# A change to a kernel

A Trainium2 kernel in Tile. Each change is traced through the code before it is run; then its result is given, and at the end why.

## The inputs

From the reference program:

~~~python
D_MODEL = 2048
BATCH = 1
SEQ = 256
DEPTH = 1
CTX_LEN = 256
GRID_W = 64
EPS = 1e-6
MLA_HEADS = 8
MLA_Q_RANK = 512
MLA_KV_RANK = 256
MLA_NOPE = 128
MLA_ROPE = 64
MLA_V = 128
MLA_SCALE = (MLA_NOPE + MLA_ROPE) ** -0.5
ROPE_BASE = 10000.0
Q_BLOCK = 128
DN_HEADS = 8
DN_DK = 128
DN_DV = 128
DN_QKV = DN_HEADS * (2 * DN_DK + DN_DV)
CONV_W = 5
CHUNK = 64
PEER_HEADS = 8
PEER_KEYS = 128
PEER_EXPERTS = PEER_KEYS * PEER_KEYS
PEER_QDIM = 256
PEER_TOPK = 16
PEER_BLOCK = 64
IN_SIZES = (MLA_Q_RANK, MLA_KV_RANK, MLA_ROPE, DN_QKV, DN_HEADS * DN_DV,
            DN_HEADS, DN_HEADS, DN_HEADS, DN_HEADS, D_MODEL, D_MODEL)
D_IN = sum(IN_SIZES)
IN_POINTS = tuple(int(p) for p in np.cumsum(IN_SIZES)[:-1])
kernel_name = 'hybrid_mla_gdn_peer_block'
_drawn_inputs = setup_inputs
def setup_inputs(seed: int = 0) -> dict:
    key = jax.random.key(seed)
    ks = jax.random.split(key, 26)
    f32 = jnp.float32
    L, D = DEPTH, D_MODEL
    def nrm(k, shape, scale=1.0):
        return jax.random.normal(k, shape, f32) * scale
    dt = jnp.exp(jax.random.uniform(ks[14], (L, 2, DN_HEADS), f32, math.log(1e-3), math.log(1e-1)))
    return {
        'x': nrm(ks[0], (BATCH, SEQ, D)),
        'c': nrm(ks[1], (BATCH, D)),
        'ctx': nrm(ks[2], (BATCH, CTX_LEN, D)),
        'c_ctx': nrm(ks[3], (D,)),
        'w_mod': nrm(ks[4], (L, D, 6 * D), 0.5 * D ** -0.5),
        'b_mod': nrm(ks[5], (L, 6 * D), 0.02),
        'norm1_w': 1.0 + nrm(ks[6], (L, D), 0.1),
        'w_in': nrm(ks[7], (L, D, D_IN), D ** -0.5),
        'mla_q_norm_w': 1.0 + nrm(ks[8], (L, MLA_Q_RANK), 0.1),
        'mla_kv_norm_w': 1.0 + nrm(ks[9], (L, MLA_KV_RANK), 0.1),
        'w_uq': nrm(ks[10], (L, MLA_Q_RANK, MLA_HEADS * (MLA_NOPE + MLA_ROPE)), MLA_Q_RANK ** -0.5),
        'w_ukv': nrm(ks[11], (L, MLA_KV_RANK, MLA_HEADS * (MLA_NOPE + MLA_V)), MLA_KV_RANK ** -0.5),
        'dn_conv_w': nrm(ks[12], (L, CONV_W, DN_QKV), CONV_W ** -0.5),
        'dn_a_log': jnp.log(jax.random.uniform(ks[13], (L, 2, DN_HEADS), f32, 1.0, 16.0)),
        'dn_dt_bias': dt + jnp.log(-jnp.expm1(-dt)),
        'dn_norm_w': 1.0 + nrm(ks[15], (L, DN_DV), 0.1),
        'w_branch_a': nrm(ks[16], (L, MLA_HEADS * MLA_V, D), (MLA_HEADS * MLA_V) ** -0.5),
        'w_branch_b': nrm(ks[17], (L, DN_HEADS * DN_DV, D), (DN_HEADS * DN_DV) ** -0.5),
        'w_out': nrm(ks[18], (L, D, D), D ** -0.5),
        'norm2_w': 1.0 + nrm(ks[19], (L, D), 0.1),
        'peer_w_q': nrm(ks[20], (L, D, PEER_HEADS * PEER_QDIM), D ** -0.5),
        'peer_sub_keys': nrm(ks[21], (L, 2, PEER_KEYS, PEER_QDIM // 2), (PEER_QDIM // 2) ** -0.5),
        'peer_u': nrm(ks[22], (L, PEER_EXPERTS, D), D ** -0.5),
        'peer_v': nrm(ks[23], (L, PEER_EXPERTS, D), PEER_HEADS ** -0.5),
        'final_norm_w': 1.0 + nrm(ks[24], (D,), 0.1),
    }
def setup_inputs(seed=0):
    import zlib
    import numpy as np
    out = dict(_drawn_inputs(seed))
    spreads = {}
    factors = {'ctx': 2.772,
     'b_mod': 3.751,
     'norm1_w': 2.863,
     'mla_q_norm_w': 8.0,
     'mla_kv_norm_w': 8.0,
     'w_uq': 3.422,
     'dn_a_log': 2.753,
     'dn_norm_w': 4.518,
     'norm2_w': 6.794,
     'peer_u': 2.672}
    for name, (base, spread) in spreads.items():
        noise = np.random.default_rng([zlib.crc32(name.encode()), seed]).standard_normal(out[name].shape)
        drawn = base * np.exp(spread * noise) if base else spread * noise
        out[name] = __import__('jax').numpy.asarray(drawn.astype(out[name].dtype))
    for name, factor in factors.items():
        out[name] = (out[name] * factor).astype(out[name].dtype)
    return out
~~~

## The kernel

This version passes the check below. Parts that the changes do not touch are left out, as marked.

~~~python
from contextlib import ExitStack
import numpy as np
import concourse.bass as bass
import concourse.tile as tile
from concourse import mybir
from concourse._compat import with_exitstack
F32 = mybir.dt.float32
F32R = mybir.dt.float32r
BF16 = mybir.dt.bfloat16
U32 = mybir.dt.uint32
AF = mybir.ActivationFunctionType
OP = mybir.AluOpType
AX = mybir.AxisListType
D = 2048
KB = 16
T = 256
TT = 512
NH = 8
EPS = 1e-6
MLA_SCALE = 192.0 ** -0.5
DK_SCALE = 128.0 ** -0.5
NEG = -1.0e30
CHUNKS = ((0, 2), (2, 6), (6, 10), (10, 14), (14, 16))
C_BMOD, C_N1, C_N2, C_QN, C_KVN, C_CONV, C_DNW, C_ALOG, C_DTB = 0, 96, 112, 128, 132, 134, 254, 255, 256
N_COL = 257
K_ID, K_IOTA, K_I16, K_PERSIST = 0, 128, 256, 272
A_PERM, A_DUPI, A_DUPP, A_COS, A_SIN, A_UF, A_UB, A_SEL = 0, 128, 256, 384, 640, 896, 1024, 1152
A_RM, N_CA = 1168, 1168 + 2 * 128
def shape_constants():
    i = np.arange(128)
    ck = np.zeros((128, K_PERSIST), np.float32)
    ck[:, K_ID:K_ID + 128] = np.eye(128)
    ck[:, K_IOTA:K_IOTA + 128] = i[None, :]
    ck[:, K_I16:K_I16 + 16] = np.arange(16)[None, :]
    ca = np.zeros((128, N_CA), np.float32)
    perm = np.zeros((128, 128), np.float32)
    for m in range(128):
        base, d = m // 32 * 32, m % 32
        if d < 16:
            perm[base + d + 16, m] = -1.0
        else:
            perm[base + d - 16, m] = 1.0
    ca[:, A_PERM:A_PERM + 128] = perm
# ... lines 44 to 51 left out
    for p in range(128):
        d = p % 64
        a = (ang_r if d < 32 else ang_c)[:, d % 16]
        ca[p, A_COS:A_COS + T] = np.cos(a)
        ca[p, A_SIN:A_SIN + T] = np.sin(a)
# ... lines 57 to 61 left out
    for d in range(2):
        low = i[None, :] < i[:, None] if d == 0 else i[None, :] > i[:, None]
        ca[:, A_RM + d * 128:A_RM + (d + 1) * 128] = np.where(low, np.float32(NEG), np.float32(0.0))
    return ck, ca
def win_order():
    r = np.arange
    tiles = {"misc": np.concatenate([r(768, 832), r(4928, 4944), np.full(16, -1), r(4944, 4960), np.full(16, -1)])}
    for h in range(8):
        tiles["q", h] = r(832 + h * 128, 832 + (h + 1) * 128)
# ... lines 71 to 75 left out
    for i in range(2):
        tiles["ckv", i] = r(512 + i * 128, 512 + (i + 1) * 128)
    for i in range(16):
        tiles["ga", i] = r(4960 + i * 128, 4960 + (i + 1) * 128)
        tiles["gb", i] = r(7008 + i * 128, 7008 + (i + 1) * 128)
    return tiles
WIN = win_order()
WIN_AT = {k: i for i, k in enumerate(WIN)}
def col_tiles(w, cols):
    k = w.shape[0] // 128
    c = np.concatenate(cols)
    g = np.take(w, np.maximum(c, 0), axis=1)
    if (c < 0).any():
        g[:, c < 0] = 0
    return np.ascontiguousarray(g.reshape(k, 128, len(cols), 128).transpose(2, 1, 0, 3))
def layout(x, c, ctx, c_ctx, w_mod, b_mod, norm1_w, w_in, mla_q_norm_w, mla_kv_norm_w, w_uq, w_ukv, dn_conv_w,
# ... lines 92 to 94 left out
    tok = np.concatenate([ctx[0], x[0]], axis=0)
    a["xT"] = np.ascontiguousarray(tok.reshape(TT, KB, 128).transpose(2, 1, 0))
    cc = np.zeros((128, KB, 32), np.float32)
    cc[:, :, 0] = c[0].reshape(KB, 128).T
    cc[:, :, 1] = c_ctx.reshape(KB, 128).T
    a["cc"] = cc
    a["crow"] = np.ascontiguousarray(c[0].reshape(1, D))
    wm = w_mod[0]
    w1 = wm[:, :2 * D].reshape(KB, 128, 2, D)
    for q, (k0, k1) in enumerate(CHUNKS):
        n = (k1 - k0) * 128
        g = 512 // n
        a["wmod1_%d" % q] = np.ascontiguousarray(
            w1[..., k0 * 128:k1 * 128].reshape(KB // g, g, 128, 2 * n).transpose(0, 2, 1, 3)).reshape(KB // g, 128, 1024)
    a["wmod2"] = np.ascontiguousarray(wm[:, 2 * D:].T.reshape(64, 128, D))
    cols = np.zeros((128, N_COL), np.float32)
# ... lines 111 to 138 left out
    a["subk"] = np.ascontiguousarray(peer_sub_keys[0].transpose(2, 0, 1))
    a["u"] = np.ascontiguousarray(peer_u[0].reshape(128, 128, KB, 128).transpose(1, 3, 2, 0)).reshape(128, 128, D)
    a["v"] = np.ascontiguousarray(peer_v[0])
    a["fnw"] = np.ascontiguousarray(final_norm_w.reshape(1, D))
# ... lines 143 to 145 left out
def tile_block(ctx: ExitStack, tc: tile.TileContext, I, out, dbg=None, upto=99):
    nc = tc.nc
    act, dve, pool, pe, sp = nc.scalar, nc.vector, nc.gpsimd, nc.tensor, nc.sync
    L, R = "left", "right"
    dbg = dbg or (lambda name, ap: None)
    def open_pool(name, bufs=1, side=None, space=None):
        st = ExitStack()
        kw = {}
        if side is not None:
            kw["side"] = side
        if space is not None:
            kw["space"] = space
        ctx.callback(st.close)
        return st.enter_context(tc.tile_pool(name=name, bufs=bufs, **kw)), st
    act.preload_act_table_set("natural_log_exp_and_others")
    kp, _ = open_pool("kp", side=L)
    st = {"extra": None}
    st["pool"], st["stack"] = open_pool("stream", side=L)
    dram, _ = open_pool("dram", space=bass.MemoryType.DRAM)
    ps_open = []
    def psum_pool(name):
        if ps_open:
            ps_open.pop()[1].close()
        ps_open.append(open_pool(name, space=bass.MemoryType.PSUM))
    def bank(tag, bufs):
        return ps_open[0][0].tile([128, 512], F32, name="ps_" + tag, tag=tag, bufs=bufs)
    def mm_ps():
        return bank("mm", 2)
    def d_ps():
        return bank("d", 3)
    def r_ps():
        return bank("r", 2)
    def o_ps():
        return bank("o", 1)
    def load_raw(src, n=1024):
        raw = st["pool"].tile([128, 1024], F32, name="raw", bufs=4)
        dst = raw[:, :n]
        if len(src.shape) == 3:
            dst = dst.rearrange("p (a b) -> p a b", a=src.shape[1])
        sp.dma_start(dst, src)
        return raw[:, :n]
    cnt = {"lo": 0}
    def split(raw):
        p, n = (st["extra"], 1) if st["extra"] is not None and cnt["lo"] % 5 == 4 else (st["pool"], 4)
        hi = p.tile([128, 512], F32R, name="hi", bufs=n)
        lo = p.tile([128, 512], F32R, name="lo", bufs=n)
        act.copy(hi, raw)
        cnt["lo"] += 1
        dve.tensor_tensor(lo, raw, hi.bitcast(F32), op=OP.subtract)
        return hi, lo
    def unit(src):
        raw = load_raw(src)
        return [split(raw[:, i:i + 512]) for i in range(0, raw.shape[-1], 512)]
    def mm3(o, lhs, rhs, start, stop, shared=False):
        lh, ll = lhs
        rh, rl = rhs
        pe.matmul(o, lh, rh, start=start, stop=False, skip_group_check=shared)
        pe.matmul(o, lh, rl, start=False, stop=False, skip_group_check=shared)
        pe.matmul(o, ll, rh, start=False, stop=stop, skip_group_check=shared)
    def blk(u, i):
        hi, lo = u[i // 4]
        i %= 4
        return hi[:, i * 128:(i + 1) * 128], lo[:, i * 128:(i + 1) * 128]
    ident = kp.tile([128, 128], F32, name="ck")
    sp.dma_start(ident, I["ck"][:, K_ID:K_ID + 128])
    cols = kp.tile([128, N_COL], F32, name="cols")
    sp.dma_start(cols, I["cols"])
    ones = kp.tile([128, 128], F32, name="ones")
    dve.memset(ones, 1.0)
    epsc = kp.tile([128, 1], F32, name="epsc")
    dve.memset(epsc, EPS)
    modc = kp.tile([128, 96], F32, name="modc")
    modx = kp.tile([128, 32], F32, name="modx")
    x1_d = dram.tile([2, 128, D], F32, name="x1_d")
    gate_d = dram.tile([32, 128, T], F32, name="gate_d")
    kr_d = dram.tile([128, TT], F32, name="kr_d")
    a_d = dram.tile([NH, 8, 128, 32], F32, name="a_d")
    q_d = dram.tile([NH, 8, 128, 32], F32, name="q_d")
    yb_d = dram.tile([128, NH, T], F32, name="yb_d")
    cq_d = dram.tile([128, 4, T], F32, name="cq_d")
    ckv_d = dram.tile([128, 2, TT], F32, name="ckv_d")
    def rstd_of(o, ss, n, tmp, newton):
        act.activation(o, ss, AF.Ln, bias=epsc, scale=1.0 / n)
        act.activation(o, o, AF.Exp, scale=-0.5)
        if newton:
            dve.tensor_scalar(tmp, ss, -0.5 / n, -0.5 * EPS, op0=OP.mult, op1=OP.add)
            dve.tensor_tensor(tmp, tmp, o, op=OP.mult)
            dve.tensor_tensor(tmp, tmp, o, op=OP.mult)
            dve.scalar_tensor_tensor(o, tmp, 1.5, o, op0=OP.add, op1=OP.mult)
    def sigmoid_of(o, x):
        act.activation(o, x, AF.Abs)
        act.activation(o, o, AF.Exp, scale=-1.0)
        act.activation(o, o, AF.Ln, bias=1.0)
        dve.scalar_tensor_tensor(o, x, 0.0, o, op0=OP.min, op1=OP.subtract)
        act.activation(o, o, AF.Exp)
    hp, st_h = open_pool("hp", side=R)
    h_hi = hp.tile([128, KB, TT], F32R, name="h_hi")
    h_lo = hp.tile([128, KB, TT], F32R, name="h_lo")
    p0, st_0 = open_pool("p0", side=L)
    cc = p0.tile([128, KB, 32], F32, name="cc")
    sp.dma_start(cc, I["cc"])
    sc_ = p0.tile([128, KB, 32], F32, name="sc_")
    sigmoid_of(sc_, cc)
    dve.tensor_tensor(sc_, sc_, cc, op=OP.mult)
    xT = p0.tile([128, KB, TT], F32, name="xT")
    psum_pool("ps1")
    selp = p0.tile([128, 2], F32, name="selp")
    for g in range(4):
        dve.tensor_copy(selp[32 * g:32 * g + 32, :], ident[32 * g:32 * g + 32, 32 * g:32 * g + 2])
    for k in range(0, KB, 4):
        sp.dma_start(xT[:, k:k + 4], I["xT"][:, k:k + 4])
    ssp = bank("mm", 2)
    for k in range(KB):
        sq = p0.tile([128, TT], F32, name="sq", bufs=2)
        act.activation(sq, xT[:, k], AF.Square)
        pe.matmul(ssp, ones, sq, start=k == 0, stop=k == KB - 1)
    rst = p0.tile([128, TT], F32, name="rst")
    tmp0 = p0.tile([128, TT], F32, name="hf", bufs=2)
    rstd_of(rst, ssp, D, tmp0, True)
    EARLY = (("misc",), (("k", 0),), (("v", 0),), (("ckv", 0),), (("ckv", 1),))
    early = {}
    wsc = p0.tile([128, 2, KB], F32, name="wsc")
    for k in range(KB):
        dve.tensor_tensor(xT[:, k], xT[:, k], rst, op=OP.mult)
    def mod_mm(q):
        n = (CHUNKS[q][1] - CHUNKS[q][0]) * 128
        g = 512 // n
        b = [bank("mm", 2) for _ in range(2 // g)]
        b = [b[i // g][:, i % g * n:i % g * n + n] for i in range(2)]
        for k in range(KB):
            if k % g == 0:
                raw = load_raw(I["wmod1_%d" % q][k // g])
            for i in range(2):
                m = (2 * k + (i ^ (k // 2 & 1))) % 4
                at = (k % g) * 2 * n + i * n
                pe.matmul(b[i][32 * m:32 * m + 32, :], sc_[:, k, :], raw[:, at:at + n],
                          start=k < 4 // g, stop=k >= KB - 4 // g, skip_group_check=True)
        return b
    def early_load(q):
        k0, k1 = CHUNKS[q]
        n = (k1 - k0) * 128
        wq_ = []
        for key in sum(EARLY, ()):
            raw = p0.tile([128, 512], F32, name="wraw", bufs=6)
            sp.dma_start(raw[:, :n], I["win"][WIN_AT[key], :, k0 * 128:k1 * 128])
            hi = p0.tile([128, 512], F32R, name="whi", bufs=7)
            lo = p0.tile([128, 512], F32R, name="wlo", bufs=7)
            act.copy(hi[:, :n], raw[:, :n])
            dve.tensor_tensor(lo[:, :n], raw[:, :n], hi[:, :n].bitcast(F32), op=OP.subtract)
            wq_.append((hi, lo))
        return wq_
    def h_part(q, b):
        k0, k1 = CHUNKS[q]
        nk = k1 - k0
        modp = o_ps()
        sb = p0.tile([128, 1024], F32, name="msb", bufs=2)
        for i in range(2):
            act.copy(sb[:, i * nk * 128:(i + 1) * nk * 128], b[i])
        for j in range(2 * nk):
            pe.matmul(modp[:, 2 * j:2 * j + 2], sb[:, j * 128:(j + 1) * 128], selp, start=True, stop=True)
        mv = modp[:, :4 * nk].rearrange("p (b r) -> p b r", r=2)
        for i in (1, 0):
            a, z = 16 * i + k0, 16 * i + k1
            dve.tensor_tensor(modc[:, a:z], mv[:, i * nk:(i + 1) * nk, 0], cols[:, C_BMOD + a:C_BMOD + z], op=OP.add)
            dve.tensor_tensor(modx[:, a:z], mv[:, i * nk:(i + 1) * nk, 1], cols[:, C_BMOD + a:C_BMOD + z], op=OP.add)
        for i, md in ((0, modx), (1, modc)):
            dve.scalar_tensor_tensor(wsc[:, i, k0:k1], md[:, 16 + k0:16 + k1], 1.0, cols[:, C_N1 + k0:C_N1 + k1],
                                     op0=OP.add, op1=OP.mult)
        for k in range(k0, k1):
            hf = p0.tile([128, TT], F32, name="hf", bufs=2)
            for i, md in ((0, modx), (1, modc)):
                sl = slice(i * T, (i + 1) * T)
                act.activation(hf[:, sl], xT[:, k, sl], AF.Identity, bias=md[:, k:k + 1], scale=wsc[:, i, k:k + 1])
            dve.tensor_copy(h_hi[:, k], hf)
            dve.tensor_tensor(h_lo[:, k], hf, h_hi[:, k].bitcast(F32), op=OP.subtract)
    def early_mm(q, wq_):
        k0, k1 = CHUNKS[q]
        it = iter(wq_)
        for keys in EARLY:
            if q == 0:
                o = (d_ps, d_ps, d_ps, r_ps, r_ps)[EARLY.index(keys)]()
                for i, key in enumerate(keys):
                    early[key] = o[:, i * T:i * T + T] if len(keys) > 1 else o
            for i, key in enumerate(keys):
                n = early[key].shape[-1]
                u = next(it)
                for kk in range(k0, k1):
                    s = slice((kk - k0) * 128, (kk - k0 + 1) * 128)
                    mm3(early[key], (u[0][:, s], u[1][:, s]), (h_hi[:, kk, TT - n:], h_lo[:, kk, TT - n:]),
                        kk == 0 and i == 0, kk == 15 and i == len(keys) - 1, len(keys) > 1)
    def silu_row(i):
        x = load_raw(I["crow"][:, i * 1024:(i + 1) * 1024].to_broadcast([128, 1024]))
        t = st["pool"].tile([128, 1024], F32, name="raw", bufs=4)
        sigmoid_of(t, x)
        dve.tensor_tensor(crow, x, t, op=OP.mult)
    b = mod_mm(0)
    for q in range(len(CHUNKS)):
        us = early_load(q)
        h_part(q, b)
        if q < len(CHUNKS) - 1:
            b = mod_mm(q + 1)
        early_mm(q, us)
# ... lines 348 to 353 left out
    macc = kp.tile([128, 64, 2], F32, name="macc")
    mod_todo = [(m, i) for i in range(2) for m in range(64)]
    def mod_unit(n=1):
        for _ in range(n):
# ... lines 358 to 360 left out
            if (m, i) == (0, 1):
                silu_row(1)
            raw = load_raw(I["wmod2"][m, :, i * 1024:(i + 1) * 1024])
            dve.scalar_tensor_tensor(raw, raw, 1.0, crow, op0=OP.mult, op1=OP.mult,
                                     accum_out=macc[:, m, i:i + 1])
            if not mod_todo:
                dve.tensor_tensor(modc[:, 32:96], macc[:, :, 0], macc[:, :, 1], op=OP.add)
                dve.tensor_tensor(modc[:, 32:96], modc[:, 32:96], cols[:, C_BMOD + 32:C_BMOD + 96], op=OP.add)
    def win_tile(key, n):
        if key in early:
            return early.pop(key)[:, :n]
        o = mm_ps()
        for i in range(2):
            u = unit(I["win"][WIN_AT[key], :, i * 1024:(i + 1) * 1024])
            mod_unit(3 if n == TT else i)
            for k in range(8):
                kk = i * 8 + k
                mm3(o[:, :n], blk(u, k), (h_hi[:, kk, TT - n:], h_lo[:, kk, TT - n:]), kk == 0, kk == 15)
        return o[:, :n]
    dn, st_dn = open_pool("dn", side=L)
    st["extra"] = dn
    crow = dn.tile([128, 1024], F32, name="crow")
    silu_row(0)
    ka = dn.tile([128, A_RM - A_UF], F32, name="ka")
    pool.dma_start(ka, I["ca"][:, A_UF:A_RM])
    masks = dn.tile([128, 2, 128], BF16, name="masks")
    o1 = win_tile(("ga", 0), T)
    o2 = win_tile(("gb", 0), T)
    raw = load_raw(I["ca"][:, A_RM:A_RM + 256], 256)
    act.copy(masks, raw.rearrange("p (a b) -> p a b", a=2))
    rc = load_raw(I["ca"][:, A_DUPI:A_UF], A_UF - A_DUPI)
    xb = dn.tile([128, 2, 4, 128], F32, name="xb")
    pool.memset(xb, 0.0)
    wz = dn.tile([128, 2, 2, 4, 128], F32, name="wz")
    pool.memset(wz, 0.0)
    identb = dn.tile([128, 128], BF16, name="identb")
    dve.tensor_copy(identb, ident)
    sel = dn.tile([128, 16], F32R, name="sel")
    dve.tensor_copy(sel, ka[:, A_SEL - A_UF:A_SEL - A_UF + 16])
    PRE = {}
    def preconv(kind, h, n):
        s = n // T
        o = win_tile((kind, h), n)
        pre = dn.tile([128, 2, T + 4], F32, name="pre", bufs=3)
        pool.memset(pre[:, :s, 0:2], 0.0)
        pool.memset(pre[:, :s, T + 2:T + 4], 0.0)
        act.copy(pre[:, :s, 2:T + 2], o.rearrange("p (s t) -> p s t", s=s))
        PRE[kind, h] = pre
    def spill(o, dst, sigmoid):
        n = o.shape[-1]
        for i in range(0, n, T):
            g = dn.tile([128, T], F32, name="gst", bufs=2)
            if sigmoid:
                sigmoid_of(g, o[:, i:i + T])
            else:
                act.copy(g, o[:, i:i + T])
            act.dma_start(dst[..., i:i + T], g)
    fills = [(k, i) for i in range(1, 16) for k in ("ga", "gb")] + [("cq", i) for i in range(4)]
    def fill(n):
        for k, i in fills[:n]:
            if k == "cq":
                spill(win_tile((k, i), T), cq_d[:, i], False)
            else:
                spill(win_tile((k, i), T), gate_d[2 * i + (k == "gb")], True)
        del fills[:n]
    F0, F1, FL = 1, 3, (2, 2, 3, 3, 4, 4, 6, 6)
    o = win_tile("misc", TT)
    mis = dn.tile([128, TT], F32, name="acc", bufs=2)
    act.copy(mis[0:64], o[0:64])
    abm = dn.tile([128, TT], F32, name="sgm", bufs=2)
    ab2 = dn.tile([128, TT], F32, name="sgm", bufs=2)
    dtb = cols[64:96, C_DTB:C_DTB + 1]
    nea = dn.tile([128, 1], F32, name="nea")
    act.activation(nea[64:96], cols[64:96, C_ALOG:C_ALOG + 1], AF.Exp)
    dve.tensor_scalar(nea[64:96], nea[64:96], -1.0, None, op0=OP.mult)
    act.activation(abm[64:96], o[64:96], AF.Abs, bias=dtb)
    act.activation(abm[64:96], abm[64:96], AF.Exp, scale=-1.0)
    act.activation(abm[64:96], abm[64:96], AF.Ln, bias=1.0)
    act.activation(ab2[64:96], o[64:96], AF.Relu, bias=dtb)
    dve.tensor_tensor(abm[64:96], abm[64:96], ab2[64:96], op=OP.add)
    dve.tensor_scalar(abm[64:96], abm[64:96], nea[64:96], None, op0=OP.mult)
    sigmoid_of(abm[96:128], o[96:128])
    cos, sin = rc[:, A_COS - A_DUPI:A_COS - A_DUPI + T], rc[:, A_SIN - A_DUPI:A_SIN - A_DUPI + T]
    pk = d_ps()
    pe.matmul(pk, rc[0:64, 0:128], mis[0:64, :], start=True, stop=True)
    pk2 = d_ps()
    pe.matmul(pk2[:, :T], rc[0:64, A_DUPP - A_DUPI:A_DUPP - A_DUPI + 128], mis[0:64, T:], start=True, stop=True)
    krs = dn.tile([128, TT], F32, name="acc", bufs=2)
    rt = dn.tile([128, T], F32, name="gst", bufs=2)
    act.copy(krs[:, :T], pk[:, :T])
    dve.tensor_tensor(rt, pk2[:, :T], sin, op=OP.mult)
    dve.tensor_tensor(krs[:, T:], pk[:, T:], cos, op=OP.mult)
    dve.tensor_tensor(krs[:, T:], krs[:, T:], rt, op=OP.add)
    act.dma_start(kr_d, krs)
    for kind in "kv":
        preconv(kind, 0, T if kind == "q" else TT)
    spill(o1, gate_d[0], True)
    spill(o2, gate_d[1], True)
    ck2 = [win_tile(("ckv", i), TT) for i in range(2)]
    sq2 = [dn.tile([128, TT], F32, name="sgm", bufs=2) for _ in range(2)]
    for i in range(2):
        act.activation(sq2[i], ck2[i], AF.Square)
    dve.tensor_tensor(sq2[0], sq2[0], sq2[1], op=OP.add)
    pn = o_ps()
    pe.matmul(pn, ones, sq2[0], start=True, stop=True)
    rsn = dn.tile([128, TT], F32, name="sgm", bufs=2)
    rstd_of(rsn, pn, 256, sq2[1], True)
    for i in range(2):
        for j in range(2):
            g = dn.tile([128, T], F32, name="gst", bufs=2)
            sl = slice(j * T, (j + 1) * T)
            dve.scalar_tensor_tensor(g, ck2[i][:, sl], cols[:, C_KVN + i:C_KVN + i + 1], rsn[:, sl],
                                     op0=OP.mult, op1=OP.mult)
            act.dma_start(ckv_d[:, i, sl], g)
    fill(F0)
    pt = d_ps()
    for c in range(4):
        pe.transpose(pt[:, c * 64:(c + 1) * 64], abm[64:128, c * 128:(c + 1) * 128], ident[64:128, 64:128])
    abT = dn.tile([128, 4, 64], F32, name="abT")
    dve.tensor_copy(abT, pt[:, :256].rearrange("p (c k) -> p c k", c=4))
    uf, ub = ka[:, 0:128], ka[:, 128:256]
    pg = d_ps()
    gcp = pg[:, 0:64].rearrange("p (d c h) -> p d c h", d=2, c=4)
    glp = pg[:, 64:128].rearrange("p (d c h) -> p d c h", d=2, c=4)
    for d in range(2):
        pe.matmul(gcp[:, d], (uf, ub)[d], abT[:, :, d * 8:d * 8 + 8], start=True, stop=True)
    for d in range(2):
        pe.matmul(glp[:, d], ones, abT[:, :, d * 8:d * 8 + 8], start=True, stop=True)
    gcs = dn.tile([128, 2, 4, 8], F32, name="gcs")
    ngc = dn.tile([128, 2, 4, 8], F32, name="ngc")
    neg = dn.tile([128, 2, 4, 8], F32, name="neg")
    egl = dn.tile([128, 2, 4, 8], F32, name="egl")
    ekd = dn.tile([128, 2, 4, 8], F32, name="ekd")
    dve.tensor_copy(gcs, gcp)
    dve.tensor_scalar(ngc, gcp, -1.0, None, op0=OP.mult)
# ... lines 496 to 500 left out
    nbt = dn.tile([128, 4, 16], F32, name="nbt")
    dve.tensor_scalar(nbt, abT[:, :, 32:48], -1.0, None, op0=OP.mult)
    nbeta = nbt.rearrange("p c (d h) -> p d c h", d=2)
    beta = abT[:, :, 32:48].rearrange("p c (d h) -> p d c h", d=2)
    pr = d_ps()
    for d in range(2):
        for c in range(4):
            pe.matmul(pr[32 * d:32 * d + 32, c * 128:(c + 1) * 128], abT[:, c, 0:32], (uf, ub)[d],
                      start=c == 0, stop=c == 3, skip_group_check=True)
    grow = dn.tile([128, TT], F32R, name="grow")
    act.copy(grow[0:64], pr[0:64])
    dve.tensor_tensor(grow[64:128], pr[0:64], grow[0:64].bitcast(F32), op=OP.subtract)
    dbg("gcs", gcs)
    dbg("abT", abT)
    dbg("grow", grow.bitcast(F32))
    def conv_silu(kind, h, n):
        s = n // T
        if (kind, h) not in PRE:
            preconv(kind, h, n)
        pre = PRE.pop((kind, h))
        acc = dn.tile([128, TT], F32, name="acc", bufs=2)
        a3 = acc[:, :n].rearrange("p (s t) -> p s t", s=s)
        j = C_CONV + ("qkv".index(kind) * 8 + h) * 5
        act.activation(a3, pre[:, :s, 0:T], AF.Copy, scale=cols[:, j:j + 1])
        for w in range(1, 5):
            dve.scalar_tensor_tensor(a3, pre[:, :s, w:w + T], cols[:, j + w:j + w + 1], a3, op0=OP.mult, op1=OP.add)
        sg = dn.tile([128, TT], F32, name="sgm", bufs=2)
# ... lines 528 to 530 left out
    def l2n(y, sg, o, n, scale):
        act.activation(sg, y, AF.Square)
        ss = d_ps()
        pe.matmul(ss[:, :n], ones, sg, start=True, stop=True)
        act.activation(sg, ss[:, :n], AF.Ln, bias=epsc)
        act.activation(sg, sg, AF.Exp, scale=-0.5)
        dve.scalar_tensor_tensor(o, y, scale, sg, op0=OP.mult, op1=OP.mult)
    H = {}
    def head_tiles(h):
        y, sg = conv_silu("k", h, TT)
        kt = dn.tile([128, TT], F32, name="kt", bufs=3)
        l2n(y, sg, kt, TT, 1.0)
        y, sg = conv_silu("v", h, TT)
        pv = d_ps()
        for c in range(4):
            pe.transpose(pv[:, c * 128:(c + 1) * 128], y[:, c * 128:(c + 1) * 128], ident)
        vt = dn.tile([128, 4, 128], F32, name="vt", bufs=3)
        act.copy(vt, pv.rearrange("p (c k) -> p c k", c=4))
        y, sg = conv_silu("q", h, T)
        qt = dn.tile([128, T], F32, name="qt", bufs=2)
# ... lines 551 to 556 left out
    ORDER = ((0, 1, 2, 3), (1, 0, 3, 2))
    def stage_a(h):
        kt, vt, qt = H[h]
        pkk = d_ps()
        for c in range(4):
            s = slice(c * 128, (c + 1) * 128)
            pe.matmul(pkk[:, s], kt[:, s], kt[:, s], start=True, stop=True)
        kk = dn.tile([128, 4, 128], F32, name="kk", bufs=1)
        act.copy(kk, pkk.rearrange("p (c k) -> p c k", c=4))
        pqk = d_ps()
        for c in range(2):
            pe.matmul(pqk[:, c * 128:(c + 1) * 128], kt[:, (c + 2) * 128:(c + 3) * 128],
                      qt[:, c * 128:(c + 1) * 128], start=True, stop=True)
        qk = dn.tile([128, T], F32, name="t1", bufs=3).rearrange("p (c k) -> p c k", c=2)
        act.copy(qk, pqk[:, :T].rearrange("p (c k) -> p c k", c=2))
        qe, at, A = {}, {}, {}
        ac = dn.tile([128, 8, 32], F32, name="ac", bufs=1)
        for d in range(2):
            pR = d_ps()
            pe.matmul(pR, sel[:, d * 8 + h:d * 8 + h + 1].to_broadcast([128, 128]), grow, start=True, stop=True)
            eg = dn.tile([128, T], F32, name="t1", bufs=3)
            act.activation(eg, pR[:, T:], AF.Exp)
            qe[d] = dn.tile([128, T], F32, name="qe", bufs=4)
            dve.tensor_tensor(qe[d], qt, eg, op=OP.mult)
            p3 = pR.rearrange("p (c k) -> p c k", c=4)
            pe.matmul(p3, identb, masks[:, d][:, None, :].to_broadcast([128, 4, 128]),
                      start=False, stop=True, skip_group_check=True)
            dd = dn.tile([128, 4, 128], F32, name="dd", bufs=1)
            for c in range(4):
                act.activation(dd[:, c], p3[:, c], AF.Exp, bias=ngc[:, d, c, h:h + 1])
            A[d] = dn.tile([128, 4, 128], F32, name="A", bufs=4)
# ... lines 588 to 591 left out
            if d == 1:
                src = d_ps().rearrange("p (c k) -> p c k", c=4)
                for c in range(4):
                    pe.transpose(src[:, c], A[d][:, c], ident)
            for b in range(4):
                p = slice(32 * b, 32 * b + 32)
                act.copy(ac[p, 4 * d:4 * d + 4], src[p, :, p])
            at[d] = dn.tile([128, 2, 128], F32, name="at", bufs=4)
# ... lines 600 to 602 left out
    XC = {}
    def solve(h):
        q = dn.tile([128, 32, 32], F32, name="qs", bufs=1)
# ... lines 606 to 608 left out
        for s in range(30, 0, -1):
            w = 31 - s
            tmp = dn.tile([128, 256], F32, name="tq", bufs=1)
# ... lines 612 to 616 left out
        xc = dn.tile([128, 8, 32], F32, name="xc", bufs=2)
        pool.dma_start(xc, q_d[h].rearrange("e p x -> p e x"))
        XC[h] = xc
    def stage_b(h):
        kt, vt, qe, at, A = H.pop(h)
        kd = {}
        pkt = d_ps()
        for c in range(4):
            pe.transpose(pkt[:, c * 128:(c + 1) * 128], kt[:, c * 128:(c + 1) * 128], ident)
        for d in range(2):
            kd[d] = dn.tile([128, 3, 128], F32, name="kd", bufs=2)
# ... lines 628 to 635 left out
        zs = dn.tile([128, T], F32, name="zs", bufs=1)
        sgz = dn.tile([128, T], F32, name="t1", bufs=3)
        sigmoid_of(sgz, o)
        dve.tensor_tensor(zs, o, sgz, op=OP.mult)
        X, XT = {}, {}
        def tr(d, x):
            p = d_ps()
            for c in range(4):
                pe.transpose(p[:, c * 128:(c + 1) * 128], x[:, c], ident)
            o = dn.tile([128, 4, 128], F32, name="XT", bufs=2)
            act.copy(o, p.rearrange("p (c k) -> p c k", c=4))
            return o
        X[0], XT[1] = xb[:, 0], xb[:, 1]
        XT[0], X[1] = tr(0, X[0]), tr(1, XT[1])
        for s in range(2):
            for d in range(2):
                pw = d_ps()
                for c in range(4):
                    pe.matmul(pw[:, c * 128:(c + 1) * 128], A[d][:, c], XT[d][:, c], start=True, stop=True)
# ... lines 655 to 657 left out
                for b in range(0, 128, 2 * n):
                    r0, c0 = (b + n, b) if d == 0 else (b, b + n)
                    act.copy(w[r0:r0 + n, :, c0:c0 + n], p4[r0:r0 + n, :, c0:c0 + n])
                px = d_ps()
                for c in range(4):
                    pe.matmul(px[:, c * 128:(c + 1) * 128], w[:, c], X[d][:, c], start=True, stop=True)
                xn = dn.tile([128, 4, 128], F32, name="X", bufs=3)
# ... lines 665 to 668 left out
        S = {}
        po = o_ps()
        first = True
        for i in range(4):
            for d in range(2):
# ... lines 674 to 677 left out
                else:
                    pks = r_ps()
                    pe.matmul(pks[:, :128], kt[:, cs], S[d], start=True, stop=True)
                    yt = dn.tile([128, 128], F32, name="y", bufs=2)
                    dve.scalar_tensor_tensor(yt, pks[:, :128], neg[:, d, c, h:h + 1], vt[:, c],
                                             op0=OP.mult, op1=OP.add)
                    y = yt
                pvn = r_ps()
                pe.matmul(pvn[:, :128], X[d][:, c], y, start=True, stop=True)
                vn = dn.tile([128, 128], F32, name="vn", bufs=3)
                dve.tensor_scalar(vn, pvn[:, :128], beta[:, d, c, h:h + 1], None, op0=OP.mult)
                if c >= 2:
                    osl = po[:, (c - 2) * 128:(c - 1) * 128]
                    qs = slice((c - 2) * 128, (c - 1) * 128)
                    pe.matmul(osl, S[d], qe[d][:, qs], start=first, stop=False, skip_group_check=True)
                    first = False
                    pe.matmul(osl, vn, at[d][:, c - 2], start=False, stop=i == 3, skip_group_check=True)
                if i < 3:
                    pS = r_ps()
                    pe.matmul(pS[:, :128], kd[d][:, i], vn, start=True, stop=True)
                    sn = dn.tile([128, 128], F32, name="S", bufs=4)
                    if i == 0:
                        dve.tensor_copy(sn, pS[:, :128])
                    else:
                        dve.scalar_tensor_tensor(sn, S[d], egl[:, d, c, h:h + 1], pS[:, :128],
                                                 op0=OP.mult, op1=OP.add)
                    S[d] = sn
        on = dn.tile([128, T], F32, name="t1", bufs=3)
# ... lines 706 to 708 left out
        sq = dn.tile([128, T], F32, name="t1", bufs=3)
        act.activation(sq, po[:, :T], AF.Square)
        pss = d_ps()
        pe.matmul(pss[:, :T], ones, sq, start=True, stop=True)
        rs = dn.tile([128, T], F32, name="t1", bufs=3)
        rstd_of(rs, pss[:, :T], 128, None, False)
        dve.scalar_tensor_tensor(on, on, cols[:, C_DNW:C_DNW + 1], rs, op0=OP.mult, op1=OP.mult)
        dve.tensor_tensor(on, on, zs, op=OP.mult)
# ... lines 717 to 739 left out
    yb_hi = b1.tile([128, NH, T], F32R, name="yb_hi")
    yb_lo = b1.tile([128, NH, T], F32R, name="yb_lo")
    ya_hi = b1.tile([128, NH, T], F32R, name="ya_hi")
    ya_lo = b1.tile([128, NH, T], F32R, name="ya_lo")
    mg = b1.tile([128, KB, T], F32, name="mg")
    xl = b1.tile([128, KB, T], F32, name="xl")
    def load_yb():
        for h in range(NH):
            y = b1.tile([128, T], F32, name="yst", bufs=2)
            sp.dma_start(y, yb_d[:, h])
            act.copy(yb_hi[:, h], y)
            dve.tensor_tensor(yb_lo[:, h], y, yb_hi[:, h].bitcast(F32), op=OP.subtract)
    def branch(i, wn, yh, yl, gi):
        u = unit(I[wn][i])
        o = mm_ps()
        for k in range(8):
            mm3(o[:, :T], blk(u, k), (yh[:, k], yl[:, k]), k == 0, k == 7)
        g = b1.tile([128, T], F32, name="g", bufs=3)
        sp.dma_start(g, gate_d[2 * i + gi])
        return o, g
    ckv_hi = b1.tile([128, 2, TT], F32R, name="ckvh")
    ckv_lo = b1.tile([128, 2, TT], F32R, name="ckvl")
# ... lines 762 to 766 left out
    ka = at_.tile([128, A_UF], F32, name="ka")
    pool.dma_start(ka, I["ca"][:, :A_UF])
    krd = at_.tile([128, TT], F32, name="krd")
    pool.dma_start(krd, kr_d)
    cos, sin = ka[:, A_COS:A_COS + T], ka[:, A_SIN:A_SIN + T]
    cq = at_.tile([128, 4 * T], F32, name="pT", bufs=1).rearrange("p (k n) -> p k n", k=4)
    pool.dma_start(cq, cq_d)
    sqs = [at_.tile([128, TT], F32, name="e", bufs=3)[:, :T] for _ in range(2)]
    act.activation(sqs[0], cq[:, 0], AF.Square)
    for k in range(1, 4):
        act.activation(sqs[1], cq[:, k], AF.Square)
        pool.tensor_tensor(sqs[0], sqs[0], sqs[1], op=OP.add)
    p = d_ps()
    pe.matmul(p[:, :T], ones, sqs[0], start=True, stop=True)
    rs = at_.tile([128, TT], F32, name="e", bufs=3)[:, :T]
    rstd_of(rs, p[:, :T], 512, sqs[1], True)
    cq_hi = at_.tile([128, 4, T], F32R, name="cqh")
    cq_lo = at_.tile([128, 4, T], F32R, name="cql")
# ... lines 785 to 789 left out
    for g in range(2):
        kn = at_.tile([128, 4, TT], F32, name="kn")
        u = unit(I["wukvk"][g])
        for h in range(4):
            o = mm_ps()
            for k in range(2):
                mm3(o, blk(u, h * 2 + k), (ckv_hi[:, k], ckv_lo[:, k]), k == 0, k == 1)
            act.copy(kn[:, h], o)
        vv = at_.tile([128, 4, 4, 128], F32, name="vv")
        u = unit(I["wukvv"][g])
        for l in range(4):
            o = mm_ps()
            ls = slice(l * 128, (l + 1) * 128)
            for k in range(2):
# ... lines 804 to 806 left out
        qn = at_.tile([128, 4, T], F32, name="qn")
        qr = at_.tile([128, 2, T], F32, name="qr")
        for i in range(3):
            u = unit(I["wuq"][g * 3 + i])
            for j in range(2):
                o = mm_ps()
                for k in range(4):
                    mm3(o[:, :T], blk(u, j * 4 + k), (cq_hi[:, k], cq_lo[:, k]), k == 0, k == 3)
                if i < 2:
                    act.copy(qn[:, i * 2 + j], o[:, :T])
                else:
                    r0 = at_.tile([128, T], F32, name="r0", bufs=1)
                    act.copy(r0, o[:, :T])
                    pr = d_ps()
                    pe.matmul(pr[:, :T], perm, r0, start=True, stop=True)
                    dve.tensor_tensor(qr[:, j], pr[:, :T], sin, op=OP.mult)
# ... lines 823 to 829 left out
        for h in range(4):
            hg = g * 4 + h
            half = slice(64 * (h % 2), 64 * (h % 2) + 64)
            pT = at_.tile([128, 4 * T], F32, name="pT", bufs=1).rearrange("p (k n) -> p k n", k=4)
            for t in range(2):
                ts = slice(t * 128, (t + 1) * 128)
                s = d_ps()
                pe.matmul(s, qn[:, h, ts], kn[:, h], start=True, stop=False)
                pe.matmul(s, qr[half, h // 2, ts], krd[half, :], start=False, stop=True)
                sm = at_.tile([128, 4], F32, name="sm", bufs=2)
                dve.tensor_reduce(sm[:, 0:1], s, axis=AX.X, op=OP.max)
                dve.tensor_scalar(sm[:, 1:2], sm[:, 0:1], -MLA_SCALE, None, op0=OP.mult)
                e = at_.tile([128, TT], F32, name="e", bufs=3)
                act.activation(e, s, AF.Exp, bias=sm[:, 1:2], scale=MLA_SCALE, accum_out=sm[:, 2:3])
                dve.reciprocal(sm[:, 3:4], sm[:, 2:3])
                dve.tensor_scalar(e, e, sm[:, 3:4], None, op0=OP.mult)
                pp = d_ps()
                for l in range(4):
                    pe.transpose(pp[:, l * 128:(l + 1) * 128], e[:, l * 128:(l + 1) * 128], ident)
                act.copy(pT[:, :, ts], pp.rearrange("p (l t) -> p l t", l=4))
            o = r_ps()
            for l in range(4):
                pe.matmul(o[:, :T], vv[:, l, h], pT[:, l], start=l == 0, stop=l == 3)
# ... lines 853 to 864 left out
    hx_hi = hxp.tile([128, KB, T], F32R, name="hx_hi")
    hx_lo = hxp.tile([128, KB, T], F32R, name="hx_lo")
    mgp, st_mg = open_pool("mgp", side=R)
    mg_hi = mgp.tile([128, KB, T], F32R, name="mg_hi")
    mg_lo = mgp.tile([128, KB, T], F32R, name="mg_lo")
    for i in range(16):
# ... lines 871 to 874 left out
        dve.tensor_tensor(mg_lo[:, i], ga, mg_hi[:, i].bitcast(F32), op=OP.subtract)
    ssp = o_ps()
    wsc = b1.tile([128, KB], F32, name="wsc")
    dve.scalar_tensor_tensor(wsc, modc[:, 64:80], 1.0, cols[:, C_N2:C_N2 + 16], op0=OP.add, op1=OP.mult)
    for i in range(16):
        o = mm_ps()
        for hf in range(2):
            u = unit(I["wout"][i, :, hf * 1024:(hf + 1) * 1024])
# ... lines 883 to 887 left out
        sq = b1.tile([128, T], F32, name="sq", bufs=3)
# ... lines 889 to 897 left out
    rs = b1.tile([128, T], F32, name="rs")
    tm = b1.tile([128, T], F32, name="tm")
    rstd_of(rs, ssp[:, :T], D, tm, True)
    for k in range(KB):
        dve.tensor_tensor(mg[:, k], mg[:, k], rs, op=OP.mult)
        act.activation(hx_hi[:, k], mg[:, k], AF.Identity, bias=modc[:, 48 + k:49 + k])
        dve.scalar_tensor_tensor(hx_lo[:, k], mg[:, k], modc[:, 48 + k:49 + k], hx_hi[:, k].bitcast(F32),
                                 op0=OP.add, op1=OP.subtract)
    for t in range(2):
        for i in range(0, 16, 4):
            p = d_ps()
            for j in range(4):
                pe.transpose(p[:, j * 128:(j + 1) * 128], xl[:, i + j, t * 128:(t + 1) * 128], ident)
            xs = b1.tile([128, 512], F32, name="xs", bufs=2)
            act.copy(xs, p)
# ... lines 913 to 919 left out
    iwt = kp.tile([128, 5, T], BF16, name="iwt")
    actp, st_act = open_pool("actp", side=L)
    JS = 72
    iot = actp.tile([128, K_PERSIST - K_IOTA], F32, name="iot")
    sp.dma_start(iot, I["ck"][:, K_IOTA:])
    iota, iota16 = iot[:, 0:128], iot[:, K_I16 - K_IOTA:]
    aa0 = actp.tile([128, JS, T], F32, name="aa0")
    aa1 = actp.tile([128, 128 - JS, T], F32, name="aa1")
    def aslot(j, n=1):
        return aa0[:, j:j + n] if j < JS else aa1[:, j - JS:j - JS + n]
    def slab(j):
        return aslot(j)[:, 0]
    subk = slab(124)
    sp.dma_start(subk.rearrange("p (a b) -> p a b", a=2), I["subk"])
    for i in range(0, 16, 2):
        o = [mm_ps(), mm_ps()]
        for hf in range(2):
            for j in range(2):
# ... lines 938 to 944 left out
    def route_bufs(t):
        big, ij = slab(116 + 2 * t), slab(117 + 2 * t)
        return big, ij, big[:, 0:128]
    def route(t, h):
        ts = slice(t * 128, (t + 1) * 128)
        big, ij, bs = route_bufs(t)
        if True:
            s0 = 84 + 8 * (h % 2)
            p = bank("g", 2)
            for hf in range(2):
                pe.matmul(p[:, hf * 128:(hf + 1) * 128], slab(100 + 2 * h + hf)[:, ts],
# ... lines 956 to 994 left out
    def route_end(t):
# ... lines 996 to 1004 left out
        dve.tensor_tensor(b3, b3, big[:, 136:144][:, :, None].to_broadcast([128, 8, 16]), op=OP.mult)
        p = bank("g", 2)
        for i, a in enumerate((ij[:, 0:128], ij[:, 128:256], bs)):
            pe.transpose(p[:, i * 128:(i + 1) * 128], a, ident)
        r1 = slab(84)[:, 0:128]
        q3 = p[:, :384].rearrange("p (a t) -> p a t", a=3)
# ... lines 1011 to 1016 left out
    def u_load(j):
        if j < 128:
            for hf in range(2):
                u_units.append(unit(I["u"][j, :, hf * 1024:(hf + 1) * 1024]))
    def u_tile(j, o):
        u_load(j + 1)
        for hf in range(2):
            u = u_units.pop(0)
            for k in range(8):
                kk = hf * 8 + k
                mm3(o, blk(u, k), (hx_hi[:, kk], hx_lo[:, kk]), kk == 0, kk == 15)
    gq, st_gq = open_pool("gq", side=L)
    def grid(g, t):
        tile_, j0 = (aa0, 0) if g == 0 else (aa1, JS)
        n = tile_.shape[1]
        p = bank("g", 2)
        pv = p[:, :4 * n].rearrange("p (t j) -> p t j", t=4)
        a = gq.tile([128, 128, 4], BF16, name="ga", bufs=2)
        b = gq.tile([128, JS, 4], BF16, name="gb", bufs=2)
        bw = gq.tile([128, 3, JS, 4], BF16, name="gbw", bufs=2)
# ... lines 1037 to 1046 left out
    iota4 = gq.tile([128, 128, 4], BF16, name="iota4")
# ... lines 1048 to 1053 left out
    for j in range(0, 128, 2):
        o = bank("y", 6)
        for i in range(2):
            u_tile(j + i, o[:, i * T:(i + 1) * T])
# ... lines 1058 to 1071 left out
    fs = gp.tile([128, 2, 8], F32, name="fs")
    def wsplit(j):
        wh = gp.tile([128, T], F32R, name="wh", bufs=4)
        wl = gp.tile([128, T], F32R, name="wl", bufs=4)
        act.copy(wh, slab(j))
        dve.tensor_tensor(wl, slab(j), wh.bitcast(F32), op=OP.subtract)
        return wh, wl
    def vmm(j, w, u, c, ts_=(0, 1)):
        for t in ts_:
            ts = slice(t * 128, (t + 1) * 128)
            if j == 0:
                y[t][c] = bank("y", 6) if c < 3 else bank("g", 2)
            mm3(y[t][c], (w[0][:, ts], w[1][:, ts]), u, j == 0, j == 127)
    def fnw_load(c):
        return load_raw(I["fnw"][:, c * 512:(c + 1) * 512].to_broadcast([128, 512]), 512)
    def out_chunk(t, c, fw):
        cs = slice(c * 512, (c + 1) * 512)
        tmp = gx.tile([128, 512], F32, name="ft", bufs=2)
        dve.tensor_tensor(tmp, y[t][c], g2r[:, cs], op=OP.mult)
        dve.tensor_tensor(x1[:, t, cs], x1[:, t, cs], tmp, op=OP.add)
        act.activation(tmp, x1[:, t, cs], AF.Square, accum_out=fs[:, t, c:c + 1])
        (pool if c < 3 else dve).tensor_tensor(x1[:, t, cs], x1[:, t, cs], fw, op=OP.mult)
    v_units = {}
    def v_load(j):
        if j < 128:
            w = wsplit(j)
            u = unit(vv_[:, j, 0:1024])
            if j % 2 == 0:
                v_units["c2"] = load_raw(vv_[:, j:j + 2, 1024:1536])
            u.append(split(v_units["c2"][:, 512 * (j % 2):512 * (j % 2) + 512]))
            v_units[j] = w, u
# ... lines 1103 to 1114 left out
    g2r = gx.tile([128, D], F32, name="g2r")
    x1 = gx.tile([128, 2, D], F32, name="x1")
# ... lines 1117 to 1162 left out
def kernel(**inputs):
    import concourse.bacc as bacc
    from concourse.bass_utils import run_bass_kernel_spmd
    arrays = layout(**{k: np.asarray(v) for k, v in inputs.items()})
    nc = bacc.Bacc("TRN2", target_bir_lowering=False, num_devices=1)
    ins = {k: nc.dram_tensor("in_" + k, a.shape, mybir.dt.from_np(a.dtype), kind="ExternalInput").ap()
           for k, a in arrays.items()}
    out = nc.dram_tensor("out", (T, D), F32, kind="ExternalOutput").ap()
    with tile.TileContext(nc) as tc:
        tile_block(tc, ins, out)
    r = run_bass_kernel_spmd(nc, [{"in_" + k: a for k, a in arrays.items()}], core_ids=[0])
    return r.results[0]["out"].reshape(1, T, D)
~~~

## The check

Each version is built for the chip and then run in the instruction-level simulator with its race detector on. The run must end, and the outputs must be finite and agree with the reference within bounds. A version can fail by a data race, a semaphore race, a deadlock, NaN or inf, wrong values, a read of memory that it has not written, or a refusal by the build. The simulator fills memory that was never written with NaN and refuses most reads of bytes that still belong to an earlier tile. Tile gives a tile its slot at its first write; tiles of one tag take their slots in the order in which the code first writes them, while other ready work may be reordered; a deadlock over slots is found when the kernel is built.

## Change 1, to the kernel above

~~~diff
--- before.py
+++ after.py
@@ -20,7 +20,7 @@
 MLA_SCALE = 192.0 ** -0.5
 DK_SCALE = 128.0 ** -0.5
 NEG = -1.0e30
-CHUNKS = ((0, 2), (2, 6), (6, 10), (10, 14), (14, 16))
+CHUNKS = tuple((k, k + 2) for k in range(0, 16, 2))
 C_BMOD, C_N1, C_N2, C_QN, C_KVN, C_CONV, C_DNW, C_ALOG, C_DTB = 0, 96, 112, 128, 132, 134, 254, 255, 256
 N_COL = 257
 K_ID, K_IOTA, K_I16, K_PERSIST = 0, 128, 256, 272
@@ -262,7 +262,7 @@
     rst = p0.tile([128, TT], F32, name="rst")
     tmp0 = p0.tile([128, TT], F32, name="hf", bufs=2)
     rstd_of(rst, ssp, D, tmp0, True)
-    EARLY = (("misc",), (("k", 0),), (("v", 0),), (("ckv", 0),), (("ckv", 1),))
+    EARLY = (("misc",), (("k", 0),), (("v", 0),), (("ckv", 0),), (("ckv", 1),), (("k", 1),))
     early = {}
     wsc = p0.tile([128, 2, KB], F32, name="wsc")
     for k in range(KB):
@@ -270,8 +270,8 @@
     def mod_mm(q):
         n = (CHUNKS[q][1] - CHUNKS[q][0]) * 128
         g = 512 // n
-        b = [bank("mm", 2) for _ in range(2 // g)]
-        b = [b[i // g][:, i % g * n:i % g * n + n] for i in range(2)]
+        o = mm_ps()
+        b = [o[:, i * n:i * n + n] for i in range(2)]
         for k in range(KB):
             if k % g == 0:
                 raw = load_raw(I["wmod1_%d" % q][k // g])
@@ -279,28 +279,27 @@
                 m = (2 * k + (i ^ (k // 2 & 1))) % 4
                 at = (k % g) * 2 * n + i * n
                 pe.matmul(b[i][32 * m:32 * m + 32, :], sc_[:, k, :], raw[:, at:at + n],
-                          start=k < 4 // g, stop=k >= KB - 4 // g, skip_group_check=True)
-        return b
+                          start=k < 2, stop=k >= KB - 2, skip_group_check=True)
+        return o
     def early_load(q):
         k0, k1 = CHUNKS[q]
         n = (k1 - k0) * 128
         wq_ = []
         for key in sum(EARLY, ()):
-            raw = p0.tile([128, 512], F32, name="wraw", bufs=6)
+            raw = p0.tile([128, 256], F32, name="wraw", bufs=12)
             sp.dma_start(raw[:, :n], I["win"][WIN_AT[key], :, k0 * 128:k1 * 128])
-            hi = p0.tile([128, 512], F32R, name="whi", bufs=7)
-            lo = p0.tile([128, 512], F32R, name="wlo", bufs=7)
+            hi = p0.tile([128, 256], F32R, name="whi", bufs=12)
+            lo = p0.tile([128, 256], F32R, name="wlo", bufs=12)
             act.copy(hi[:, :n], raw[:, :n])
             dve.tensor_tensor(lo[:, :n], raw[:, :n], hi[:, :n].bitcast(F32), op=OP.subtract)
             wq_.append((hi, lo))
         return wq_
-    def h_part(q, b):
+    def h_part(q, o):
         k0, k1 = CHUNKS[q]
         nk = k1 - k0
-        modp = o_ps()
-        sb = p0.tile([128, 1024], F32, name="msb", bufs=2)
-        for i in range(2):
-            act.copy(sb[:, i * nk * 128:(i + 1) * nk * 128], b[i])
+        sb = p0.tile([128, 512], F32, name="msb", bufs=2)
+        act.copy(sb, o)
+        modp = o
         for j in range(2 * nk):
             pe.matmul(modp[:, 2 * j:2 * j + 2], sb[:, j * 128:(j + 1) * 128], selp, start=True, stop=True)
         mv = modp[:, :4 * nk].rearrange("p (b r) -> p b r", r=2)
@@ -323,7 +322,7 @@
         it = iter(wq_)
         for keys in EARLY:
             if q == 0:
-                o = (d_ps, d_ps, d_ps, r_ps, r_ps)[EARLY.index(keys)]()
+                o = (d_ps, d_ps, d_ps, r_ps, r_ps, o_ps)[EARLY.index(keys)]()
                 for i, key in enumerate(keys):
                     early[key] = o[:, i * T:i * T + T] if len(keys) > 1 else o
             for i, key in enumerate(keys):
@@ -452,8 +451,8 @@
     dve.tensor_tensor(krs[:, T:], pk[:, T:], cos, op=OP.mult)
     dve.tensor_tensor(krs[:, T:], krs[:, T:], rt, op=OP.add)
     act.dma_start(kr_d, krs)
-    for kind in "kv":
-        preconv(kind, 0, T if kind == "q" else TT)
+    for kind, h in (("k", 0), ("v", 0), ("k", 1)):
+        preconv(kind, h, TT)
     spill(o1, gate_d[0], True)
     spill(o2, gate_d[1], True)
     ck2 = [win_tile(("ckv", i), TT) for i in range(2)]
@@ -461,7 +460,7 @@
     for i in range(2):
         act.activation(sq2[i], ck2[i], AF.Square)
     dve.tensor_tensor(sq2[0], sq2[0], sq2[1], op=OP.add)
-    pn = o_ps()
+    pn = d_ps()
     pe.matmul(pn, ones, sq2[0], start=True, stop=True)
     rsn = dn.tile([128, TT], F32, name="sgm", bufs=2)
     rstd_of(rsn, pn, 256, sq2[1], True)
~~~

### Trace

1. Hunks in order.
- `CHUNKS`: eight chunks of two k-blocks, so n = 256, g = 2, nk = 2 everywhere; `layout` builds `wmod1_0..7`.
- `EARLY`: gains `("k", 1)`, six keys.
- `mod_mm`: one "mm" bank `o`, halves `b[0]`, `b[1]`; `start=k < 2`, `stop=k >= KB - 2`; returns `o`.
- `early_load`: "wraw", "whi", "wlo" become [128, 256], bufs 12.
- `h_part`: "msb" becomes [128, 512]; one `act.copy(sb, o)`; `modp = o` replaces the "o" bank.
- `early_mm`: the sixth key takes `o_ps`.
- `preconv` also runs for `("k", 1)`; tag "pre", bufs 3, pool `dn`.
- `pn` moves from tag "o" to tag "d".

2. Shapes. With g = 2, `layout` reshapes to (8, 2, 128, 512), then (8, 128, 1024). `k // g` runs 0..7. `at` is 0 and 256 for even k, 512 and 768 for odd k, each 256 wide, so the last slice ends at 1024. Chunk 7 is (14, 16), and `kk == 15` sets the stop flag in `early_mm`. All indices are in range.

3. Start flags in `mod_mm`. `4 // g` equals 2, so the values equal the old ones for g = 2; traced anyway. The Trainium skill, "PSUM — Partial Sum Buffer", states that a first matmul clears the written-bits of the bank on the quadrants it writes, and that a later matmul without the flag overwrites where the bit is clear and adds where it is set; it warns that two open groups in one bank and quadrant cannot both start.
- k=0: m = 0 for i=0, 1 for i=1, both start.
- k=1: m = 2, 3, both start. Each quadrant has now been cleared once.
- k=2: `k // 2 & 1` = 1, so i=0 gives m = 1 and i=1 gives m = 0: the other halves, bits clear, overwrite.
- k=3: i=0 gives m = 3, i=1 gives m = 2, overwrite.
- k=4: m = 0, 1, accumulate. k=15: i=0 gives (30+1)%4 = 3, i=1 gives 2.
No start follows k=1, so no partial sum is lost. All four quadrants of both halves are written, so `act.copy(sb, o)` reads 128 x 512 written values.

4. `modp = o`. Can the selector matmuls overwrite `o` before the copy has read it? They read `sb[:, j*128:(j+1)*128]`, which the single `act.copy(sb, o)` writes in full, so each waits on the completed copy. j runs 0..3: `sb` columns up to 512, `modp` columns 0..7. The layout of `sb` is as before: i=0 in columns 0..255, i=1 in 256..511. The lhsT has 128 columns, so all four quadrants are written, each with `start=True`: bits are cleared, earlier columns keep their data, stale sums in columns 0..7 are overwritten. `mv = modp[:, :8]` reads exactly those columns. The vector reads for i=1 need j=2, 3, and j=3 is the last matmul into the bank; the skill's "TensorE: Matmul & The Clock Gate" states that matmuls start and end in program order, so no vector read overlaps a write to that bank. Does a new group on a bank with shared groups trouble the group check? The matmuls at k=14, 15 carry `stop` for four (half, quadrant) pairs, one per quadrant: (0,1), (1,0), (0,3), (1,2). Every quadrant receives a stop, and those matmuls skip the check. The Trainium skill does not say how groups are tracked for this check; this stays a small open risk.

5. PSUM slots in the chunk loop. Tags: mm 2 + d 3 + r 2 + o 1 = 8 banks, unchanged. "mm": `ssp` slot A, `mod_mm(0)` slot B, `mod_mm(1)` slot A after `rstd_of` has read `ssp`, `mod_mm(2)` slot B after the vector reads of `h_part(0)`, which come earlier in the code. `mod_mm(7)` follows `h_part(6)` and needs only chunk 5's bank. "o" is taken at q=0 by `("k", 1)`; `h_part` no longer asks for it, so nothing waits on that slot inside the loop.

6. Weight slots. Each chunk takes six tiles per tag; 12 slots hold two chunks. `early_load(2)` needs the tiles of chunk 0; "whi" and "wlo" are last read by `early_mm(0)`, which depends on `early_load(0)` and `h_part(0)`. No cycle forms. Space per partition: old 6x2 + 7x2 + 7x2 = 40 KiB plus "msb" 8 KiB; new 36 KiB plus 4 KiB. The pool shrinks. `[:, :n]` covers the whole 256 columns, and `s` ends at 256.

7. "d" slots afterwards. They are held by misc, k0, v0. `pk = d_ps()` needs one: misc is released after `sigmoid_of(abm[96:128], o[96:128])` and the earlier reads. `pk2` needs another: that of `pk` once it is read, or the slot of k0 or v0, freed by `act.copy` in `preconv`, later in code but depending on a "pre" slot. That dependence is unchanged by the diff. New: `pn = d_ps()`. By then `pk`, `pk2`, k0 and v0 have all their readers earlier in the code, none depending on `pn`. `pn` is written whole by one matmul with start and read by `rstd_of`; `pt`, `pg`, `pr` follow, with `pn` released after `rstd_of`, and `pt` after its copy to `abT`. The slots suffice.

8. "pre" slots. k0, v0, k1 now hold all three. `win_tile(("k", 1), TT)` pops the early bank, written over all 512 columns by `mm3` with start at `kk == 0`, and the copy frees "o" before `po = o_ps()`. In `head_tiles(0)`: `conv_silu("k", 0)` pops k0 and its last reader is the w=4 `scalar_tensor_tensor`; v0 likewise; `conv_silu("q", 0)` calls `preconv`, the fourth tile, which waits for k0's release, earlier in code. k1 stays until `conv_silu("k", 1)` finds it in `PRE` and skips the projection; v1 and q1 rotate through the other slots. The head loop (lines 717 to 739) and the tail of `head_tiles` are left out; a further `preconv` or use of "o" there cannot be seen. With slots taken from a free pool, two remain in rotation.

9. `mod_unit` count. One `win_tile` with n = TT vanishes, so six calls go. Does the list of 128 still empty? T tiles give 1 each: ga and gb 32, cq 4, q 8 = 44. TT tiles give 6 each: k and v, 14 before (84), 13 now (78). Before: 128 without any further tile; now 122. The gate tile `o` in `stage_b` (`zs`, width T) has its projection in left-out lines 628 to 635; eight more T tiles would give 130, which covers 128. Lines 358 to 360 and 717 to 739 decide this and are left out. If six units stayed undone, `modc[:, 32:96]` would never be written and `wsc` would read it. The printed lines show neither a drain nor a shortfall; `sigmoid_of(sgz, o)` shows that a T-wide projection per head exists.

10. Weighing. No fault follows from the printed lines. The riskiest new access is the selector matmul into `o`, closed by `act.copy(sb, o)` writing the `sb` it reads. The remaining risks are the `mod_unit` margin (130 against 128), the full "pre" tag, and the group check. A pass is forecast.

Verdict before the run: it passes the check (chance of passing: 77 in 100).

### Result

The version deadlocked.

~~~text
DeadlockException: Deadlock detected!
Tile sgm_1567 (needed by I-1569, InstActivation from kernel.py::461) is waiting for a slot of tag 'sgm' (without tag= or offset=, a tile's tag is its name) of pool 'dn' (bufs=2); all of that tag's slots are held by sgm_1513, sgm_1566.
Tile pre_2209 (needed by I-2210, InstMemset from kernel.py::404) is waiting for a slot of tag 'pre' (without tag= or offset=, a tile's tag is its name) of pool 'dn' (bufs=3); all of that tag's slots are held by pre_1548, pre_1821, pre_2113.
Tile acc_1825 (needed by I-1826, InstActivation from kernel.py::523) is waiting for a slot of tag 'acc' (without tag= or offset=, a tile's tag is its name) of pool 'dn' (bufs=2); all of that tag's slots are held by acc_1709, acc_1729.
Tile ps_mm_2233 (needed by I-2244, InstMatmult from kernel.py::202) is waiting for a slot of tag 'mm' of pool 'ps1' (bufs=2); all of that tag's slots are held by ps_mm_1592, ps_mm_2137.
Tile hi_2319 (needed by I-2321, InstTensorCopy from kernel.py::192) is waiting for a slot of tag 'hi' (without tag= or offset=, a tile's tag is its name) of pool 'dn' (bufs=1); all of that tag's slots are held by hi_2236.
Tile hi_2349 (needed by I-2351, InstTensorCopy from kernel.py::192) is waiting for a slot of tag 'hi' (without tag= or offset=, a tile's tag is its name) of pool 'stream' (bufs=4); all of that tag's slots are held by hi_2240, hi_2270, hi_2274, hi_2315.
Tile raw_2436 (needed by I-2437, InstDMACopy from kernel.py::185) is waiting for a slot of tag 'raw' (without tag= or offset=, a tile's tag is its name) of pool 'stream' (bufs=4); all of that tag's slots are held by raw_2313, raw_2347, raw_2392, raw_2426.
If the tiles on a line above must be live at the same time, raise bufs= for their tag or give some of them another tag.
  line 1170, in kernel: with tile.TileContext(nc) as tc:
~~~

## Trying a fix

The first line of the message decides. Tag "sgm" has two slots: sgm_1513 is `abm`, sgm_1566 is `sq2[0]`, and sgm_1567 is `sq2[1]`, waiting at its Square. `abm` is released only by the four transposes into `pt = d_ps()`. The change made `pn` a "d" tile too, and `pn` stands before `pt`, so `pt` cannot be written first. `pn` needs the sum of `sq2[0]` and `sq2[1]`. The cycle is `sq2[1]`, `abm`, `pt`, `pn`, `sq2[1]`; step 7 counted slots and missed this order. The waits on "pre", "acc", "mm", "hi" and "raw" are for later work queued behind it. A repair must take `pn` out of the "d" order. Tag "o" does so without another bank: `preconv("k", 1)` empties it earlier. No other printed tile was moved into tag "d".

~~~diff
--- before.py
+++ after.py
@@ -461,5 +461,5 @@
         act.activation(sq2[i], ck2[i], AF.Square)
     dve.tensor_tensor(sq2[0], sq2[0], sq2[1], op=OP.add)
-    pn = d_ps()
+    pn = o_ps()
     pe.matmul(pn, ones, sq2[0], start=True, stop=True)
     rsn = dn.tile([128, TT], F32, name="sgm", bufs=2)
~~~

With `pn` on "o", `pt` follows `pk2` in the "d" order, so the transposes can release `abm` for `sq2[1]`. The "o" slot is free after the copy of k1, which needs only the third "pre" slot. PSUM stays at eight banks. Risks that the deadlock may have hidden are k1 holding a "pre" slot through head 0, the likely count of 130 `mod_unit` calls against 128, and the reuse of `o` as `modp`. None shows a fault in printed lines. Chance of passing: 85 in 100.

The patched version passed the check.

The pass confirms that `pn` in tag "d" closed the cycle; the waits on "pre", "acc", "mm", "hi" and "raw", some resting on left-out lines, also went. It leaves the `mod_unit` count of 130 likely only, and the patched version was not run on a chip. The patch cures the fault for the check and undoes just the `pn` line; the eight chunks, the early `("k", 1)` and `modp = o` stay. The try's "A repair must take `pn` out of the "d" order" is too strict. The cycle also opens if the `pt` transposes are written before `pn` in the code, or if "sgm" gets a third slot and the pool has room for it.

## Why change 1 failed

The rule is the check's own: tiles of one tag are first written in code order, while other ready work may be reordered. Before the change `pn = o_ps()` stood outside tag "d", so the `pt` transposes could run ahead of the work on `sq2`, although they come later in the code.

On a chip. The build stops while the instructions are being ordered, so no program exists and nothing reaches a chip.

The trace in hindsight. Step 7 went wrong: "`pn` is written whole by one matmul with start and read by `rstd_of`; `pt`, `pg`, `pr` follow ... The slots suffice." It counted free "d" slots and never asked what the new order, `pn` before `pt`, cost the other tags. No step visited tag "sgm".

The printed lines held the whole case, so step 10's "No fault follows from the printed lines" is false as well. Two live tiles already fill "sgm" when `sq2[1]` is to be written, unless `pt` runs early.

Step 10 ranked the selector matmul as the riskiest access and named three other risks. The patched version keeps those lines unchanged, so none of them fails the check. The counts in steps 5, 6 and 9 recount correctly: 8 banks, 48 to 40 KiB, and 122 `mod_unit` units without the `zs` gate tiles of `stage_b` (step 9's "six calls" are six units, from two calls).

To carry over. When a tile moves into another tag, check whether it now precedes, in write order, a later tile of that tag whose early run frees a slot that the moved tile's own inputs need. List the live tiles of each small-bufs tag feeding it, with their last readers.
